# A change to a kernel

A Trainium2 kernel in raw Bass. Each change is traced through the code before it is run; then its result is given, and at the end why.

## The inputs

From the reference program:

~~~python
D_MODEL = 1024
BATCH = 1
SEQ = 512
DEPTH = 2
DEC_BATCH = 8
DEC_SEQ = 8
PAST_LEN = 2048
PAGE_SIZE = 128
D_MIX = D_MODEL
HEAD_DIM = 64
D_ATTN = D_MIX // 2
N_HEADS_A = D_ATTN // HEAD_DIM
ROPE_THETA = 500000.0
IDX_HEADS = 8
IDX_DIM = 64
TOPK_MAX = 256
Q_BLOCK = 128
D_POOL = D_MIX // 4
POOL_WINDOWS = (2, 4, 8, 16)
N_POOL_GROUPS = len(POOL_WINDOWS)
POOL_GROUP_DIM = D_POOL // N_POOL_GROUPS
POOL_STATE = max(POOL_WINDOWS) - 1
D_SGU = D_MIX - D_ATTN - D_POOL
SGU_HEADS = 4
SGU_HEAD_DIM = D_SGU // SGU_HEADS
CHUNK = 128
EPS = 1e-6
NEG_INF = -1e30
IN_SPLIT = (D_ATTN, D_ATTN, D_ATTN, IDX_HEADS * IDX_DIM, IDX_DIM, IDX_HEADS, D_ATTN,
            D_POOL, D_POOL, D_SGU, D_SGU, D_SGU)
IN_OFFSETS = tuple(int(o) for o in np.cumsum(IN_SPLIT)[:-1])
D_IN = int(sum(IN_SPLIT))
kernel_name = 'hybrid_dsa_pool_sgu_decode_step'
_drawn_inputs = setup_inputs
def setup_inputs(seed: int = 0) -> dict:
    key = jax.random.key(seed)
    ks = jax.random.split(key, 16)
    f32 = jnp.float32
    n_pages = PAST_LEN // PAGE_SIZE
    n_used = DEC_BATCH * n_pages
    n_pool = (n_used * 5) // 4
    page_table = jax.random.permutation(ks[0], n_pool)[:n_used].reshape(DEC_BATCH, n_pages).astype(jnp.int32)
    nrm = lambda k, s: jax.random.normal(k, s, f32)
    x_prompt = nrm(ks[1], (BATCH, SEQ, D_MODEL))
    x_sample = nrm(ks[2], (DEC_BATCH, DEC_SEQ, D_MODEL))
    cache_k = nrm(ks[3], (DEPTH, n_pool, PAGE_SIZE, N_HEADS_A, HEAD_DIM))
    cache_v = nrm(ks[4], (DEPTH, n_pool, PAGE_SIZE, N_HEADS_A, HEAD_DIM))
    cache_kidx = nrm(ks[5], (DEPTH, n_pool, PAGE_SIZE, IDX_DIM))
    state_pool = nrm(ks[6], (DEPTH, DEC_BATCH, POOL_STATE, D_POOL))
    norm_pre = 1.0 + 0.05 * nrm(ks[7], (DEPTH, D_MODEL))
    w_in = nrm(ks[8], (DEPTH, D_MODEL, D_IN)) * D_MODEL ** -0.5
    pool_w = nrm(ks[9], (DEPTH, N_POOL_GROUPS, POOL_GROUP_DIM, POOL_GROUP_DIM)) * POOL_GROUP_DIM ** -0.5
    pool_scale = 1.0 + 0.1 * nrm(ks[10], (DEPTH, D_POOL))
    sgu_w = nrm(ks[11], (DEPTH, SGU_HEADS, CHUNK, CHUNK)) * CHUNK ** -0.5
    sgu_b = 1.0 + 0.05 * nrm(ks[12], (DEPTH, SGU_HEADS, CHUNK))
    sgu_norm = 1.0 + 0.05 * nrm(ks[13], (DEPTH, D_SGU))
    w_out = nrm(ks[14], (DEPTH, D_MIX, D_MODEL)) * D_MIX ** -0.5
    norm_post = 1.0 + 0.05 * nrm(ks[15], (DEPTH, D_MODEL))
    return {'x_prompt': x_prompt, 'x_sample': x_sample, 'cache_k': cache_k, 'cache_v': cache_v,
            'cache_kidx': cache_kidx, 'state_pool': state_pool, 'page_table': page_table,
            'norm_pre': norm_pre, 'w_in': w_in, 'pool_w': pool_w, 'pool_scale': pool_scale,
            'sgu_w': sgu_w, 'sgu_b': sgu_b, 'sgu_norm': sgu_norm, 'w_out': w_out, 'norm_post': norm_post}
def setup_inputs(seed=0):
    import zlib
    import numpy as np
    out = dict(_drawn_inputs(seed))
    spreads = {}
    factors = {}
    for name, (base, spread) in spreads.items():
        noise = np.random.default_rng([zlib.crc32(name.encode()), seed]).standard_normal(out[name].shape)
        drawn = base * np.exp(spread * noise) if base else spread * noise
        out[name] = __import__('jax').numpy.asarray(drawn.astype(out[name].dtype))
    for name, factor in factors.items():
        out[name] = (out[name] * factor).astype(out[name].dtype)
    return out
~~~

## The kernel

This version passes the check below. Parts that the changes do not touch are left out, as marked.

~~~python
from contextlib import ExitStack
import numpy as np
import concourse.bass as bass
from concourse import mybir
F32 = mybir.dt.float32
I32 = mybir.dt.int32
BF16 = mybir.dt.bfloat16
ALU = mybir.AluOpType
ACT = mybir.ActivationFunctionType
AX_X = mybir.AxisListType.X
D = 1024
DEPTH = 2
SEQ = 512
NB, TQ = 8, 8
PAST = 2048
PAGE = 128
NPG = PAST // PAGE
H, HD = 8, 64
DA = H * HD
DP = 256
# ... lines 21 to 23 left out
EPS = 1e-6
BIG = 1e30
P = 128
NS = NB * TQ
NROW = SEQ + NS
PT_TILES = SEQ // P
ST = PT_TILES
# ... lines 31 to 36 left out
NCH = NPG // 4
BITS = 31
HK = PAST // 2
HKN = HK + NS
# ... lines 41 to 48 left out
def _pack():
    parts = []
    def add(name, a):
        a = np.asarray(a, np.float32)
        a = a.reshape(a.shape[0], -1)
        full = np.zeros((P, a.shape[1]), np.float32)
# ... lines 55 to 61 left out
    for rt in range(PT_TILES):
# ... lines 63 to 93 left out
    sp, sh, sr, sq = pr // 32, (pr // 16) % 2, (pr // TQ) % 2, pr % TQ
# ... lines 95 to 117 left out
SP_KEYS = (((2, 0), (2, 2), (3, 0), (3, 2), (2, 1), (2, 3), (3, 1)), ((2, 0), (3, 0), (2, 2), (3, 2), (2, 1), (3, 1), (2, 3), (3, 3)))
POOL_KEYS = (((0, 0), (0, 2), (1, 0), (0, 1), (0, 3), (1, 1)), ((0, 0), (0, 2), (0, 1), (0, 3)))
ACT_KEYS = (((1, 2), (3, 3), (1, 3)), ((1, 0), (1, 2), (1, 1), (1, 3)))
# ... lines 121 to 134 stand in the diff
    tiles[3 + l:3 + l] = [("z", l, "qi", ST)]
    tiles += [("z", l, "qi", 0), ("z", l, "qi", 1), ("z", l, "q", ST), ("z", l, "qi", 2), ("z", l, "qi", 3)]
    tiles += [("z", l, "q", rt) for rt in range(PT_TILES)]
# ... lines 138 to 144 left out
    slots = [([], [], [], [], []) for _ in tiles]
    FRONT, ROWS_A, COLS, ROWS_B, BACK = range(5)
    def put(n, part, *steps, layer=l):
# ... lines 148 to 158 stand in the diff
        put(0, FRONT, ("norm", 3))
        put(1, FRONT, ("xT", ST))
        put(2, FRONT, ("xT", 3))
        for n, s in enumerate(KEY_STEPS[1][4:]):
            put(n, BACK, s)
    put(at["kg", ST] + 2, FRONT, ("kis",), ("whx",))
    put(at["qi", ST] + 1, FRONT, ("qis",))
    for (name, rt), n in at.items():
        if name in ("kg", "qi", "q", "k"):
            put(n, FRONT, ("rope", "ki" if name == "kg" else name, rt))
    put(at["kg", ST], FRONT, ("wexp",))
    put(at["q", ST], FRONT, ("sgus",))
    for rt in range(PT_TILES):
        put(at["qi", rt] + 1 + (rt >= 2), FRONT, ("T", "qi", rt))
# ... lines 173 to 179 stand in the diff
    for name in ("q", "k"):
        for rt in range(PT_TILES):
            put(at[name, rt] + 2, FRONT, ("T", name, rt))
    put(14, BACK, ("silu", "ys"))
# ... lines 184 to 191 left out
    for rt in RTP:
# ... lines 193 to 195 left out
        put(n, ROWS_A if n in LOGITS_FIRST else ROWS_B, ("L", i, c))
# ... lines 197 to 199 left out
    for kind, p in PAGE_SEQ:
        for j in range(NCH):
            n = places.pop(0)
            put(n, COLS, (kind, p, j))
# ... lines 204 to 215 stand in the diff
        put(n2, part2, *[("mk", p, j) for j in range(3, NCH + 1)], ("mx", p))
        put(n3, ROWS_B, ("exp", p))
    pairs = [(i, c) for i in range(1, PT_TILES) for c in range(NC4)]
    for (n, part), (i, c) in zip(PI_PLACES, pairs):
        put(n, part, ("pi", i, c))
# ... lines 221 to 224 left out
    for i, n, a, b in ((1, 20, 0, 6), (1, 21, 6, 12), (1, 22, 12, 16), (2, 22, 0, 3), (2, 23, 3, 11), (2, 24, 11, 16),
                       (3, 24, 0, 2), (3, 25, 2, 6), (3, 26, 6, 10), (3, 27, 10, 14), (3, 28, 14, 16)):
        put(n, BACK, ("psel", i, a, b))
    put(29, BACK, ("pmask",))
    for rt in RTP:
        put(at["uv", rt], BACK, ("ln", rt))
# ... lines 231 to 238 stand in the diff
        put(n + 1, COLS, ("pl", rt))
        put(n + 2, COLS if rt == ST else FRONT, ("py", rt))
        if rt != ST:
            put(n + 3, FRONT, ("yT", rt))
    put(34, BACK, ("silu", "ga"))
    for i, n in enumerate((34, 35, 38, 42)):
# ... lines 245 to 255 stand in the diff
            put(n, FRONT, ("P2", i, c))
    last = {rt: n_out + max(m for m, o in enumerate(OUTS[l]) if o[0] == rt) for rt in RTP}
    for rt in RES[l]:
        if l + 1 == DEPTH and rt == ST:
# ... lines 260 to 273 left out
        for part in parts:
            steps += part
    return steps
STEPS = [s for l in range(DEPTH) for s in _layer(l)]
# ... lines 278 to 285 left out
PAGE_NO = {s: n for n, s in enumerate(PAGES)}
TILES_OF = {}
for _s in STEPS:
    if _s[0] == "z":
        TILES_OF.setdefault((_s[1], CHUNK[_s[2]][0]), []).append(_s)
# ... lines 291 to 299 stand in the diff
    if kind == "P2":
        return [("P",) + s[1:] + (1,)]
# ... lines 302 to 305 left out
    kind = s[0]
    if kind in ("qis", "kis", "whx", "sgus", "H", "mk", "yo", "pl", "sg", "py", "gT", "gaS", "yT"):
        return [s]
    if kind in ("xT", "L"):
# ... lines 310 to 315 left out
    bank, before, last, n = {}, {}, {2: None, 3: None, 6: None}, 0
# ... lines 317 to 348 left out
def _weights_in():
    full, count = [], [0, 0]
# ... lines 351 to 363 left out
def build(nc, x_prompt, x_sample, k_pages_t, v_pages_n, kidx_t, state_pool, page_order, norm_pre_t, w_in, pool_w,
# ... lines 365 to 368 left out
    with ExitStack() as ctx:
        def sb(name, cols, dt=F32):
            return ctx.enter_context(nc.sbuf_tensor(name, [P, cols], dt))
        def sem(name):
            return ctx.enter_context(nc.semaphore(name))
        bank = [ctx.enter_context(nc.psum_tensor(f"bank{i}", [P, 512], F32)) for i in range(8)]
        act_banks, pvp_banks, acc_bank = bank[0:2], bank[4:6], bank[7]
# ... lines 376 to 378 left out
        SCP = {1: r1[:, 0:256], 2: r1[:, 256:640], 3: r1[:, 4640:5152]}
        KIP = r1[:, 640:1152]
        MSK = r1[:, 2048:2592].bitcast(BF16)
        SC = r1[:, 2592:2592 + HKN]
# ... lines 383 to 396 left out
        r2 = sb("r2", NC4 * SEQ)
# ... lines 398 to 401 left out
        qbx = sb("qbx", NC4 * NB * 32)
# ... lines 403 to 405 left out
        ZA = za[:, :].rearrange("p (t d) -> p t d", t=5)
        ZB = zb[:, :].rearrange("p (t d) -> p t d", t=5)
        RPI = [za[:, i * 512:(i + 1) * 512] for i in range(4)]
# ... lines 409 to 411 left out
        SHN = [sh[:, i * NKEY:i * NKEY + NS] for i in range(2)]
        SHC = [sh[:, i * NKEY + NS:(i + 1) * NKEY] for i in range(2)]
# ... lines 414 to 426 left out
        YS = gr[:, 4096:5376].rearrange("p (t d) -> p t d", t=5)
        small = sb("small", 1088)
        QIS = small[:, 0:256].rearrange("p (a n) -> p a n", a=PAIRS)
        WHX = small[:, 256:512].rearrange("p (e a n) -> p e a n", e=2, a=PAIRS)
        KINT = small[:, 512:576]
        KNT = small[:, 576:832].rearrange("p (c n) -> p c n", c=NC4)
# ... lines 433 to 438 left out
        repb = sb("repb", 2 * P, BF16)
# ... lines 440 to 449 left out
        NEWMASK, LATER, QUERY = const("newmask"), const("later"), const("query", NS)
# ... lines 451 to 453 left out
        table = sb("table", NB * NPG, I32)
        wt = sb("wt", 4 * P)
# ... lines 456 to 471 left out
        SS, VAR, RSTD = stats[:, 0:16], stats[:, 16:32], stats[:, 32:48]
        bn = sb("bn", 6 + 10)
        BN6, MV = bn[:, 0:6], bn[:, 6:16].rearrange("p (t e) -> p t e", t=5)
        NB_, SM, MXP = sb("nb", 32), sb("sm", 32), sb("mxp", 32)
# ... lines 476 to 483 left out
        const_in, small_in, table_in = sem("const_in"), sem("small_in"), sem("table_in")
        gpre_in, gpost_in, ident_in = sem("gpre_in"), sem("gpost_in"), sem("identity_in")
        x_in = [sem(f"x_in{i}") for i in range(5)]
        x_back = [sem(f"x_back{i}") for i in range(5)]
        w_in_s = [sem("w_slot0_in"), sem("w_slot1_in")]
        w_first_in, root_ready, o_squared = sem("first_w_in"), sem("root_ready"), sem("out_squares_done")
# ... lines 490 to 495 stand in the diff
        ln_var, ln_root = sem("gating_var_ready"), sem("gating_sqrt_done")
        ovar_ready, ostd_in = sem("out_var_ready"), sem("out_sqrt_done")
        roped = sem("roped")
        ki_doubled = sem("indexer_keys_doubled")
        qi2_ready, wexp_ready, wt_ready = sem("qi2_ready"), sem("wexp_ready"), sem("gating_weights_ready")
        pi_full, pi_free = sem("prompt_score_banks_full"), sem("prompt_score_banks_emptied")
        s_full, s_free, s_free1 = sem("score_banks_full"), sem("score_banks_emptied"), sem("odd_score_banks_emptied")
        rs_free = sem("relu_used")
        madd_ready, pmask_ready = sem("mask_ready"), sem("prompt_mask_ready")
        group_used = sem("page_group_used")
        smax_ready, exp_done = sem("sample_max_ready"), sem("sample_exp_done")
        out_full, od_ready = sem("sample_out_full"), sem("own_heads_ready")
        vn_ready, y_ready = sem("vn_ready"), sem("gating_branch_ready")
        silu_done = sem("silu_done")
        nb_ready, p_ready, pv_done = sem("prompt_max_ready"), sem("prompt_exp_done"), sem("prompt_pv_done")
        gs_ready = sem("head_gates_ready")
        rep_ready = sem("mask_rows_ready")
# ... lines 513 to 518 stand in the diff
            return NO[s] + 1
        def act_filled(*u):
            return ACT_FULL[u]
        def act_emptied(*u):
            return ACT_NO[u] + 1
# ... lines 524 to 532 left out
        def load_keys(eng, kind, l, pair, j, arrived, halves=(0, 1)):
# ... lines 534 to 542 left out
        def keys_free(eng, l, pair):
# ... lines 544 to 546 left out
                eng.wait_ge(dve_free, max(dve_emptied("gT", l - 1, 3), dve_emptied("yT", l - 1, ST), dve_emptied("gaS", l - 1)))
            else:
                eng.wait_ge(act_full, max(act_filled("turn", l - 1, 3, j) for j in range(NCH + 1)))
# ... lines 550 to 556 stand in the diff
            load_rows(0)
            d0 = 0
# ... lines 559 to 564 stand in the diff
            for pair, j in SP_KEYS[0]:
                load_keys(sp, mybir.EngineType.SP, 0, pair, j, sp_keys_in)
            def page_nos(q, n):
                return nc.values_load_multi_w_load_instructions(
                    table[0:1, bass.ds(q, n)], engines=(mybir.EngineType.SP,), min_val=0, max_val=n_pool - 1,
                    skip_runtime_bounds_check_because="page_table names pages of the pool")[1]
            def load_groups(cache, l, nos, used):
                for gi in (0, 2):
                    if used is not None:
                        sp.wait_ge(group_used, used + gi)
# ... lines 575 to 577 left out
            for l in range(DEPTH):
# ... lines 579 to 582 left out
                for n, (phase, pair) in enumerate(PAGE_SEQ):
                    cache = k_pages_t if phase == "K" else v_pages_n
                    first = (l * len(PAGE_SEQ) + n) * NCH
                    if n == 0:
                        sp.wait_ge(s_full, done("S", l, 0, PAIRS - 1))
# ... lines 588 to 591 left out
            for rt in RES[-1]:
                sp.wait_ge(x_new, done("res", DEPTH - 1, rt))
                sp.dma_start(x_rows(y_prompt, y_sample, rt), X[rt][0:rows(rt), :]).then_inc(st_y, 16)
            sp.wait_ge(st_y, 16 * 5)
        @block.gpsimd
        def _(pool):
            n_id = CONST["query"][0] + CONST["query"][1]
            def load_w(n, g):
                l, i = divmod(n, NW)
                behind = _weight_loads(n)
                if behind[g] is not None:
                    pool.wait_ge(act_full, act_filled(*behind[g]))
# ... lines 604 to 627 left out
            def load_small(l):
# ... lines 629 to 633 left out
                pool.dma_start(stt_[0:NB * NSTATE, :], state_pool[l].rearrange("b s d -> (b s) d")).then_inc(small_in, 16)
                pool.dma_start(pscale[:, :], pool_scale[l:l + 1, :].partition_broadcast(P)).then_inc(small_in, 16)
                pool.dma_start(gsgu[:, :], sgu_norm[l:l + 1, :].partition_broadcast(P)).then_inc(small_in, 16)
                pool.dma_start(pool_sample[l, :, 0:NSTATE - TQ, :], state_pool[l, :, TQ:NSTATE, :]).then_inc(st_state, 16)
# ... lines 638 to 641 left out
            pool.dma_start(cst[:, n_id:], consts[:, n_id:]).then_inc(const_in, 16)
            pool.dma_start(bits[:, :], bit_table).then_inc(const_in, 16)
            pool.dma_start(r2[:, 0:2 * P], selectors).then_inc(const_in, 16)
            pool.wait_ge(table_in, 16)
# ... lines 646 to 649 left out
            for s in STEPS:
# ... lines 651 to 669 left out
                elif kind == "z" and s[2] == "v":
                    rt = s[3]
                    pool.wait_ge(act_free, act_emptied(*s))
# ... lines 673 to 675 left out
                elif kind == "z" and s[2:] == ("xg", PT_TILES - 1):
                    pool.wait_ge(act_free, act_emptied(*s))
                    pool.dma_start(pool_prompt[l, 0, :, :], ZA[P - NSTATE:P, PT_TILES - 1, 0:DP]).then_inc(st_xb, 16)
                elif kind == "yT" and s[2] == ST:
# ... lines 680 to 686 stand in the diff
                elif kind == "xl":
                    rt = s[2]
# ... lines 689 to 691 left out
                    else:
                        pool.wait_ge(smax_ready, done("mx", l, PAIRS - 1))
                        pool.wait_ge(act_full, act_filled("P", l, 3, NC4 - 1, 1))
# ... lines 695 to 706 left out
                elif kind == "ldsmall" and l + 1 < DEPTH:
                    pool.wait_ge(dve_free, max(dve_emptied("py", l, ST), dve_emptied("sg", l, ST)))
# ... lines 709 to 712 left out
                        keys_free(pool, l, pair)
                    load_keys(pool, mybir.EngineType.Pool, l, pair, j, pool_keys_in)
# ... lines 715 to 721 stand in the diff
                pool.wait_ge(st_x[i], 16)
        @block.scalar
        def _(act):
            def full(*u):
                act.wait_ge(act_full, act_filled(*u))
                return act_banks[ACT_NO[u] % 2]
            def copy_z(l, name, rt):
                m = rows(rt)
                if name == "kg":
                    if rt == (ST if l == 0 else 0) and l > 0:
                        act.wait_ge(st_cv, 16 * l)
# ... lines 733 to 739 stand in the diff
                elif name == "k":
                    if rt == RTO[0]:
# ... lines 742 to 755 left out
                if name == "kg":
                    if rt == ST:
# ... lines 758 to 760 left out
                        ins = copy(YS[0:m, rt, 92:DP], b[NS:2 * NS, 0:164], ACT.Copy)
                    else:
                        copy(ZB[0:m, rt, 0:HD], b[0:m, 0:HD], ACT.Copy)
                        copy(WI[0:m, rt, :], b[0:m, HD:HD + H], ACT.Copy, scale=float(H) ** -0.5)
                        ins = copy(YS[0:m, rt, :], b[0:m, 72:328], ACT.Copy)
                else:
                    dst = {"qi": ZA, "q": ZA, "k": ZB, "v": V, "uv": ZB, "ga": GA, "xg": ZA}[name]
                    if rt == ST:
                        copy(dst[0:m, rt, 0:256], b[0:NS, 0:256], ACT.Copy)
                        ins = copy(dst[0:m, rt, 256:512], b[NS:2 * NS, 0:256], ACT.Copy)
                    else:
# ... lines 772 to 778 stand in the diff
                            part = slice(t * HD, (t + 1) * HD)
                            dst = QBX[part].rearrange("p (e k) b n -> p e k b n", k=2)
                            src = b[part, 0:256].rearrange("p (e k b q) -> p e k b q", e=2, k=2, b=NB)
                            e0 = (2 * k + t) * TQ
                            ins = nc.scalar.activation(dst[:, :, k, :, e0:e0 + TQ], src[:, :, k, :, :], ACT.Copy)
                elif rt == ST:
                    ins = nc.scalar.activation(KNT, b[:, 0:256].rearrange("p (c n) -> p c n", c=NC4), ACT.Copy)
# ... lines 786 to 792 stand in the diff
                    act.wait_ge(x_in[rt], 16)
                else:
# ... lines 795 to 801 stand in the diff
                nc.scalar.activation(RSTD[0:m, rt:rt + 1], VAR[0:m, rt:rt + 1], ACT.Sqrt).then_inc(rstd_in, 1)
            def copy_turned_weights(l, p, j):
                n = NO["turn", l, p, j]
                b = full("turn", l, p, j)
# ... lines 806 to 812 left out
                nc.scalar.activation(RS[n % 2][:, 0:w], b[:, 0:w], ACT.Copy).then_inc(act_free, 1)
            def out(l, rt, j):
# ... lines 815 to 826 left out
                if rt == ST:
                    nc.scalar.activation(o[:, 0:256], b[0:NS, 0:256], ACT.Copy)
                    nc.scalar.activation(o[:, 256:512], b[NS:2 * NS, 0:256], ACT.Copy).then_inc(act_free, 1)
                else:
                    nc.scalar.activation(o, b[:, :], ACT.Copy).then_inc(act_free, 1)
                act.wait_ge(act_free, act_emptied("out", l, rt, j))
# ... lines 833 to 835 left out
            for s in STEPS:
# ... lines 837 to 839 left out
                elif kind == "keys":
                    pair, j, u = s[2:]
                    if NO[s] == 0:
                        act.wait_ge(table_in, 16)
# ... lines 844 to 850 left out
                elif kind == "kip":
# ... lines 852 to 855 left out
                    nc.scalar.activation(KIP, b[:, :], ACT.Copy).then_inc(act_free, 1)
                elif kind == "S":
# ... lines 858 to 864 left out
                    nc.scalar.activation((RSX if j < 2 else RSN)[2 * p][:, 0:w], bank[4 + 2 * (p % 2)][:, 0:w], ACT.Relu).then_inc(s_free, 1)
# ... lines 866 to 878 left out
                elif kind == "pi":
# ... lines 880 to 885 left out
                    for t in range(2):
                        ins = nc.scalar.activation(RPI[2 * (n % 2) + t][:, 0:w], pvp_banks[t][:, 0:w], ACT.Relu)
# ... lines 888 to 907 left out
                elif kind == "lnr":
                    act.wait_ge(ln_var, l + 1)
                    for rt in RTO:
                        m = rows(rt)
                        ins = nc.scalar.activation(RSTD[0:m, 5 + rt:6 + rt], VAR[0:m, 5 + rt:6 + rt], ACT.Sqrt)
                    ins.then_inc(ln_root, 1)
                elif kind == "E":
# ... lines 915 to 918 left out
                    for t in range(2):
                        z, n = SP_[2 * (m % 2) + t][:, 0:w], i * H + 2 * c + t
                        ins = nc.scalar.activation(z, z, ACT.Exp, bias=NB_[:, n:n + 1], scale=HD ** -0.5,
# ... lines 922 to 949 left out
        def _(dve):
# ... lines 951 to 955 left out
            def also(ins):
                steps[0] += 1
                ins.then_inc(step, 1)
            def full(*u):
                dve.wait_ge(dve_full, dve_filled(*u))
                return bank[DVE_BANK[u]]
# ... lines 962 to 1035 left out
            def mask_piece(l, p, j):
                dve.wait_ge(act_free, act_emptied("K", l, p, j) if j < NCH else act_emptied("snew", l, p))
                b = full("mk", l, p, j)
                part = SHC[p % 2][:, j * 512:(j + 1) * 512] if j < NCH else SHN[p % 2]
# ... lines 1040 to 1058 left out
            def norm(l, rt):
# ... lines 1060 to 1097 left out
            def row_stats(l, rt):
                m = rows(rt)
                dve.wait_ge(act_free, act_emptied("z", l, "uv", rt))
                then(nc.vector.bn_stats(BN6[0:m, :], ZB[0:m, rt, DP:2 * DP]))
                then(nc.vector.bn_aggr(MV[0:m, rt, :], BN6[0:m, :]))
                ins = nc.vector.tensor_scalar(VAR[0:m, 5 + rt:6 + rt], MV[0:m, rt, 1:2], EPS, None, ALU.add)
                if rt == RTP[-1]:
                    ins.then_inc(ln_var, 1)
# ... lines 1106 to 1115 left out
            def gate(l, rt):
                m = rows(rt)
                b = full("sg", l, rt)
                if rt == ST:
                    for h in range(4):
                        u = ZB[0:m, rt, h * HD:(h + 1) * HD]
                        ins = nc.vector.scalar_tensor_tensor(u, b[0:m, h * HD:(h + 1) * HD], sbt[0:m, 4 + h:5 + h], u, ALU.add, ALU.mult)
                    own, y = ZB[0:m, rt, 0:DP], YS[0:m, rt, :]
                else:
                    for e in range(2):
# ... lines 1126 to 1128 left out
                        ins = nc.vector.scalar_tensor_tensor(u, z, sbt[:, h:h + 1], u, ALU.add, ALU.mult)
                    own, y = (a[:, 0:PT_TILES, rt * P:(rt + 1) * P] for a in (ZB, YS))
                ins.then_inc(dve_free, 1)
                dve.wait_ge(dve_free, dve_emptied("sg", l, rt))
                dve.wait_ge(silu_done, done("silu", l, "ys"))
                nc.vector.tensor_tensor(y, y, own, ALU.mult).then_inc(y_ready, 1)
            def scale_pool(l, rt):
# ... lines 1136 to 1139 left out
                nc.vector.tensor_tensor(YP[0:m, rt, :], YP[0:m, rt, :], b[0:m, 0:DP], ALU.mult).then_inc(dve_free, 1)
# ... lines 1141 to 1158 left out
            def scale_out(l, rt, j):
                dve.wait_ge(act_free, act_emptied("out", l, rt, j))
                dve.wait_ge(gpost_in, 16 * (l + 1))
# ... lines 1162 to 1172 stand in the diff
                if kind == "norm":
                    norm(l, s[2])
                elif kind == "xT":
# ... lines 1176 to 1188 left out
                elif kind == "whx":
                    b = full(*s)
                    for t in range(2):
                        part = slice(t * HD, (t + 1) * HD)
                        src = b[part, 0:NS].rearrange("p (a e q) -> p e a q", a=PAIRS, e=2)
                        for par in range(2):
                            c0 = t * 16 + par * TQ
                            ins = nc.vector.tensor_copy(WHX[part, par, :, c0:c0 + TQ], src[:, par, :, :])
# ... lines 1197 to 1202 stand in the diff
                            QIS[part].rearrange("p a (h q) -> p h a q", h=H),
# ... lines 1204 to 1212 stand in the diff
                    b = full(*s)
                    nc.vector.tensor_tensor(WS[0:NS].rearrange("p h (b t) -> p h b t", b=NB),
                                            b[0:NS, 0:32].rearrange("p (h t) -> p h t", h=4).unsqueeze(2).to_broadcast([NS, 4, NB, TQ]),
                                            BLOCK.rearrange("p (b t) -> p b t", b=NB).unsqueeze(1).to_broadcast([NS, 4, NB, TQ]), ALU.mult)
                    nc.vector.tensor_copy(sbt[0:NS, 4:8], b[0:NS, 32:36]).then_inc(dve_free, 1)
                elif kind == "S":
                    j, p = s[2:]
                    w = 512 if j < 2 else NS
                    if j == 0 and p == 0 and l > 0:
                        dve.wait_ge(out_full, l * PAIRS)
                        dve.wait_ge(act_full, act_filled("out", l - 1, *OUTS[l - 1][-1]))
# ... lines 1224 to 1226 left out
                    nc.vector.tensor_scalar((RSX if j < 2 else RSN)[2 * p + 1][:, 0:w], bank[5 + 2 * (p % 2)][:, 0:w], 0.0, None, ALU.max)\
                        .then_inc(s_free1, 1)
                elif kind == "H":
# ... lines 1230 to 1234 left out
                    if j < 2:
                        ins = nc.vector.tensor_copy(SC[:, j * 512:(j + 1) * 512], b[:, :])
                    else:
                        ins = nc.vector.tensor_tensor(SC[:, HK:HKN], b[:, 0:NS], NEWMASK, ALU.add)
                    ins.then_inc(dve_free, 1)
# ... lines 1240 to 1257 left out
                elif kind == "pi":
# ... lines 1259 to 1262 left out
                    for t in range(2):
                        wcol = WI[:, i, 2 * c + t:2 * c + t + 1]
                        z = RPI[2 * (n % 2) + t][:, 0:w]
                        if c == 0 and t == 0:
                            ins = nc.vector.tensor_scalar(SCP[i], z, wcol, None, ALU.mult)
                        else:
                            ins = nc.vector.scalar_tensor_tensor(SCP[i], z, wcol, SCP[i], ALU.mult, ALU.add)
                        if t == 0 or c == NC4 - 1:
                            then(ins)
                        else:
                            ins.then_inc(rs_free, 1)
# ... lines 1274 to 1290 left out
                elif kind == "gT":
# ... lines 1292 to 1296 left out
                    ins = nc.vector.tensor_tensor(y, y, pvp_banks[i % 2][:, :].rearrange("p (c n) -> p c n", c=NC4), ALU.mult)
                    ins.then_inc(dve_free, 1)
# ... lines 1299 to 1320 left out
                elif kind == "gaS":
                    b = full(*s)
                    dve.wait_ge(dve_free, dve_emptied("yo", l, PAIRS - 1))
# ... lines 1324 to 1329 left out
        def _(pe):
            def act_bank(*u):
                n = ACT_NO[u]
# ... lines 1333 to 1338 stand in the diff
                    last_s[s[1]] = NO[s] + 1
            def dve_bank(*u):
# ... lines 1341 to 1343 left out
                if DVE_BANK[u] == 6:
                    pe.wait_ge(s_free, last_s[DVE_SCORED[u]])
                    pe.wait_ge(s_free1, last_s[DVE_SCORED[u]])
# ... lines 1347 to 1356 left out
            def project_tile(l, name, rt):
# ... lines 1358 to 1363 left out
                pe.wait_ge(dve_free, dve_emptied("xT", l, rt, 1))
# ... lines 1365 to 1370 left out
                mm.then_inc(act_full, 1)
            def k_step(l, p, j):
                s = PAGE_NO["K", l, p, j]
                bk = act_bank("K", l, p, j)
                for u in range(2):
# ... lines 1376 to 1380 left out
                    for k in range(2):
                        for par in range(2):
# ... lines 1383 to 1386 left out
                                               tile_position=(0, r0), skip_group_check=True)
                            if k == 1:
# ... lines 1389 to 1395 stand in the diff
                            r0 = par * NS + e * 32
                            mm = pe.matmul(bk[r0:r0 + 32, 0:NS], QBX[:, 2 * e + k, 2 * p + par, :],
                                           KNT[:, 2 * e + k, :], start=(k == 0), stop=(k == 1),
                                           tile_position=(0, r0), skip_group_check=True)
                mm.then_inc(act_full, 1)
            def v_step(l, p, j):
                n = NO["turn", l, p, j]
                pe.wait_ge(act_free, act_emptied("turn", l, p, j))
# ... lines 1404 to 1423 left out
                else:
                    pe.wait_ge(act_free, act_emptied("z", l, "v", ST))
# ... lines 1426 to 1432 left out
            def turn(l, p, j):
# ... lines 1434 to 1442 left out
                t.then_inc(act_full, 1)
            def scores(l, j, p):
# ... lines 1445 to 1460 left out
                for par in range(2):
                    part = slice(par * HD, (par + 1) * HD)
# ... lines 1463 to 1478 left out
            def pooled(l, rt):
                m = rows(rt)
                b = dve_bank("pl", l, rt)
                pe.wait_ge(act_free, act_emptied("z", l, "xg", rt))
# ... lines 1483 to 1505 left out
            def prompt_values(l, i, c):
                m = NO["PV", l, i, c]
                pe.wait_ge(act_free, act_emptied(*_last_turned(l, i, c)))
                if c == 0:
                    pe.wait_ge(act_free, act_emptied("z", l, "v", i))
# ... lines 1511 to 1524 left out
            pe.wait_ge(init_done, 1)
            for s in STEPS:
                kind, l = s[:2]
                if kind == "xT":
                    rt = s[2]
                    m = rows(rt)
                    pe.wait_ge(xn_ready, done("norm", l, rt))
# ... lines 1532 to 1537 left out
                elif kind == "z":
                    project_tile(*s[1:])
                elif kind == "T":
# ... lines 1541 to 1551 stand in the diff
                    for rt in range(PT_TILES):
                        t = pe.transpose(b[:, rt * P:(rt + 1) * P], ZB[:, rt, 128:256], IDENT)
                    t.then_inc(act_full, 1)
# ... lines 1555 to 1568 left out
                elif kind == "sgus":
                    b = dve_bank(*s)
                    pe.wait_ge(const_in, 48)
# ... lines 1572 to 1581 left out
                elif kind == "pi":
                    i, c = s[2:]
                    w = (i + 1) * P
# ... lines 1585 to 1591 stand in the diff
                        part = slice(t * HD, (t + 1) * HD)
                        mm = pe.matmul(pvp_banks[t][:, 0:w], QIT[part, c, i * P:(i + 1) * P], KIP[part, 0:w], start=True, stop=True)
# ... lines 1594 to 1600 stand in the diff
                elif kind == "mk":
                    p, j = s[2:]
                    b = dve_bank(*s)
# ... lines 1604 to 1618 left out
                        mm = pe.matmul(b[:, c * 32:(c + 1) * 32], OD[p % 2][:, c * P:(c + 1) * P], TARGET, start=True, stop=True)
                    mm.then_inc(dve_full, 1)
                elif kind == "L":
# ... lines 1622 to 1628 stand in the diff
                        pe.matmul(b[:, 0:w], QT[part, c, i * P:(i + 1) * P], KT[part, c, 0:w], start=True, stop=True).then_inc(dve_full, 1)
                elif kind == "P":
                    i, c = s[2:]
# ... lines 1632 to 1638 left out
                    tr.then_inc(act_full, 1)
                elif kind == "P2":
# ... lines 1641 to 1645 left out
                    tr.then_inc(act_full, 1)
# ... lines 1647 to 1661 left out
                elif kind == "sg":
# ... lines 1663 to 1673 left out
                    else:
                        pe.wait_ge(vn_ready, max(done("vn", l, t) for t in range(PT_TILES)))
# ... lines 1676 to 1747 left out
        args.append(nc.dram_tensor(name, a.shape, _mybir.dt.from_np(a.dtype), kind="ExternalInput").ap())
# ... lines 1749 to 1754 left out
~~~

## The check

Each version is built for the chip and then run in the instruction-level simulator with its race detector on. The run must end, and the outputs must be finite and agree with the reference within bounds. A version can fail by a data race, a semaphore race, a deadlock, NaN or inf, wrong values, a read of memory that it has not written, or a refusal by the build. The simulator fills memory that was never written with NaN and refuses most reads of bytes that still belong to an earlier tile.

## Change 1, to the kernel above

~~~diff
--- before.py
+++ after.py
@@ -121,14 +121,14 @@
 KEY_STEPS = [[("keys", pair, j, u) for pair, j in ACT_KEYS[l] for u in range(2)] for l in range(DEPTH)]
 def keys_asked(queue, l, odd):
     return sum(8 for n in range(l + 1) for _, j in queue[n] if j % 2 == odd)
-LOGITS_FIRST = (25, 26, 28, 32, 34, 35, 36, 39)
+LOGITS_FIRST = (25, 26, 27, 28, 32, 34, 35, 36, 39)
 TURNS_AT = ((20, 0, 0, (0,)), (20, 4, 0, (1,)), (21, 4, 0, (2,)), (22, 4, 0, (3,)), (23, 0, 0, (4,)),
             (27, 4, 1, (0,)), (29, 4, 1, (1,)), (30, 4, 1, (2,)), (31, 4, 1, (4, 3)),
             (36, 4, 2, (0,)), (37, 4, 2, (1,)), (38, 0, 2, (2,)), (39, 4, 2, (4, 3)),
             (40, 4, 3, (0,)), (41, 4, 3, (1,)), (42, 4, 3, (2,)), (43, 4, 3, (4, 3)))
-MASKS_AT = ((0, (18, 4), (19, 0), 19), (1, (20, 0), (20, 4), 21), (2, (29, 4), (30, 0), 30), (3, (36, 4), (37, 0), 37))
+MASKS_AT = ((0, (18, 4), (19, 0), 19), (1, (20, 0), (20, 4), 21), (2, (29, 4), (30, 0), 30), (3, (36, 0), (37, 0), 37))
 PLACES = [10, 11, 12, 13, 14, 16, 17, 18, 20, 21, 22, 23, 24, 25, 26, 27, 28, 30, 31, 32] + list(range(33, 45))
-PI_PLACES = [(n, part) for n in (18, 19, 20, 21, 22) for part in (1, 3)] + [(23, 1), (24, 3)]
+PI_PLACES = [(18, 1), (18, 3), (19, 1)] + [(n, part) for n in (20, 21, 22, 23) for part in (1, 3)] + [(24, 3)]
 def _layer(l):
     tiles = [("z", l, "kg", rt) for rt in range(PT_TILES)]
     tiles[3 * l:3 * l] = [("z", l, "kg", ST)]
@@ -148,11 +148,10 @@
         slots[n][part].extend((s[0], layer) + s[1:] for s in steps)
     pre = []
     if l == 0:
-        pre = [("norm", 0, ST), ("norm", 0, 0), ("xT", 0, ST), ("xT", 0, 0)]
-        put(0, FRONT, ("norm", 1), ("norm", 2))
-        put(1, FRONT, ("xT", 1), ("norm", 3))
-        put(2, FRONT, ("xT", 2))
-        put(3, FRONT, ("xT", 3))
+        pre = [("norm", 0, ST), ("norm", 0, 0), ("xT", 0, ST), ("xT", 0, 0), ("norm", 0, 1), ("norm", 0, 2)]
+        put(0, FRONT, ("xT", 1), ("norm", 3))
+        put(1, FRONT, ("xT", 2))
+        put(2, FRONT, ("xT", 3))
         for n, s in zip((1, 2, 2, 3, 3, 4), KEY_STEPS[0]):
             put(n, BACK, s)
     else:
@@ -173,7 +172,7 @@
     s0 = 6
     put(s0, BACK, *[("S", j, p) for j in (0, 2) for p in range(PAIRS)], ("H", 0), ("H", 2), *[("S", 1, p) for p in range(PAIRS)])
     put(at["kg", 3] + 2, FRONT, ("kip",))
-    put(s0 - 1, FRONT, ("wt",))
+    put(s0 + 1, FRONT, ("wt",))
     put(s0 + 1, COLS, ("H", 1))
     put(at["q", ST] + 1, FRONT, ("T", "q", ST))
     put(at["k", ST] + 2, ROWS_A, ("T", "k", ST))
@@ -204,12 +203,13 @@
             if kind == "V":
                 if j == NCH - 1:
                     put(n, COLS, ("V", p, NCH), ("od", p))
-                    put(n + 1 + (p < 2), FRONT, ("yo", p))
+                    put(n + 1 + (p == 1), FRONT, ("yo", p))
             elif j == NCH - 1 and p >= 2:
                 put(n, COLS, ("snew", p))
-    put(17, COLS, ("snew", 0), ("snew", 1))
+    put(17, COLS, ("snew", 0))
+    put(18, COLS, ("snew", 1))
     for n, part, p, js in TURNS_AT:
-        if (n, part) != (38, FRONT):
+        if (n, part) not in ((20, FRONT), (38, FRONT)):
             put(n, part, *[("turn", p, j) for j in js])
     for p, (n, part), (n2, part2), n3 in MASKS_AT:
         put(n, part, *[("mk", p, j) for j in range(3)])
@@ -231,8 +231,7 @@
     put(30, FRONT, ("lnr",))
     put(30, BACK, ("vn", 0), ("vn", 1))
     put(31, BACK, ("vn", 2), ("vn", 3), ("vn", ST))
-    put(32, FRONT, ("sg", 0))
-    put(34, FRONT, ("sg", 1))
+    put(34, FRONT, ("sg", 0), ("sg", 1))
     put(37, COLS, ("sg", ST))
     for rt in RTP:
         n = at["xg", rt]
@@ -245,11 +244,11 @@
         put(n, BACK, ("gs", i))
     for i, n in enumerate((35, 38, 42, 44)):
         put(n, FRONT, ("gT", i))
-    put(38, BACK, ("xl", 0), ("xl", 1), ("gpost",))
+    put(40, BACK, ("xl", 0), ("xl", 1), ("gpost",))
     put(44, BACK, ("xl", 2), ("xl", ST), ("xl", 3), ("ldsmall",))
     put(45, ROWS_A, ("yT", ST), ("gaS",))
     for n, part, p, js in TURNS_AT:
-        if (n, part) == (38, FRONT):
+        if (n, part) in ((20, FRONT), (38, FRONT)):
             put(n, part, *[("turn", p, j) for j in js])
     for (i, c), n in zip(HPAIRS, heads[1:] + [42]):
         if i >= 2:
@@ -291,9 +290,10 @@
     elif _s[0] == "out":
         TILES_OF.setdefault((_s[1], len(CHUNKS) + _s[3]), []).append(_s)
 CHUNK_OF = {t: n for n, ts in TILES_OF.items() for t in ts}
+EARLY_T = {s: n for n, s in enumerate(s for s in STEPS if s[0] == "T" and (s[2] != "k" or s[3] == ST))}
 def _act_uses(s):
     kind, l = s[:2]
-    if kind in ("z", "T", "kip", "K", "snew", "turn", "out"):
+    if kind in ("z", "kip", "K", "snew", "turn", "out") or kind == "T" and s not in EARLY_T:
         return [s]
     if kind == "P":
         return [s + (0,)]
@@ -490,6 +490,8 @@
         sp_keys_in, pool_keys_in, act_keys_in = ([sem(f"{q}_{h}_indexer_keys_in") for h in ("even", "odd")] for q in ("sp", "pool", "act"))
         group_in = [sem(f"page_group{i}_in") for i in range(4)]
         act_full, act_free = sem("act_bank_full"), sem("act_bank_emptied")
+        t_full, t_free = sem("turn_bank_full"), sem("turn_bank_emptied")
+        idle_ready = sem("zeros_ready")
         dve_full, dve_free = sem("dve_bank_full"), sem("dve_bank_emptied")
         init_done, pw_zeroed = sem("init_done"), sem("pool_w_zeroed")
         sq_done, var_ready, rstd_in, xn_ready = (sem(n) for n in ("squares_done", "var_ready", "sqrt_done", "xn_ready"))
@@ -513,6 +515,7 @@
         x_new = sem("x_new")
         step = sem("vector_step")
         st_k, st_v, st_ki, st_xb, st_cv = (sem(n) for n in ("k_stored", "v_stored", "ki_stored", "xb_stored", "cv_stored"))
+        st_xs = sem("sample_xb_stored")
         st_state, st_y = sem("state_stored"), sem("y_stored")
         st_x = [sem(f"x{i}_stored") for i in range(5)]
         def done(*s):
@@ -550,7 +553,6 @@
                 eng.wait_ge(dve_full, dve_filled("yo", l - 1, 3))
         @block.sync
         def _(sp):
-            sp.dma_start(table[0:1, :], page_order).then_inc(table_in, 16)
             def load_rows(rt):
                 sp.dma_start(X[rt][0:rows(rt), :], x_rows(x_prompt, x_sample, rt)).then_inc(x_in[rt], 16)
             load_rows(ST)
@@ -559,6 +561,7 @@
             for c0, w in CHUNKS[0][1]:
                 sp.dma_start(W[0][:, :, d0:d0 + w], w_in[0][:, c0:c0 + w].rearrange("(k p) n -> p k n", p=P)).then_inc(w_first_in, 16)
                 d0 += w
+            sp.dma_start(table[0:1, :], page_order).then_inc(table_in, 16)
             for rt in range(1, PT_TILES):
                 load_rows(rt)
             sp.wait_ge(table_in, 16)
@@ -680,7 +683,7 @@
                     pool.wait_ge(act_free, act_emptied("z", l, "xg", ST))
                     for b in range(NB):
                         pool.dma_start(pool_sample[l, b, NSTATE - TQ:NSTATE, :],
-                                       ZA[b * TQ:(b + 1) * TQ, ST, 0:DP]).then_inc(st_xb, 16)
+                                       ZA[b * TQ:(b + 1) * TQ, ST, 0:DP]).then_inc(st_xs, 16)
                 elif kind == "sg" and s[2] == ST:
                     pool.wait_ge(vn_ready, done("vn", l, ST))
                     pool.dma_start(chunkv_sample[l].rearrange("b t d -> (b t) d"), ZB[0:NS, ST, DP:2 * DP]).then_inc(st_cv, 16)
@@ -715,7 +718,8 @@
             pool.wait_ge(st_k, 16 * 5 * DEPTH)
             pool.wait_ge(st_v, 16 * 5 * DEPTH)
             pool.wait_ge(st_ki, 16 * 5 * DEPTH)
-            pool.wait_ge(st_xb, 16 * 9 * DEPTH)
+            pool.wait_ge(st_xb, 16 * DEPTH)
+            pool.wait_ge(st_xs, 16 * NB * DEPTH)
             pool.wait_ge(st_state, 16 * DEPTH)
             pool.wait_ge(st_cv, 16 * DEPTH)
             for i in range(5):
@@ -733,7 +737,7 @@
                         act.wait_ge(x_new, done("res", l - 1, RES[l - 1][-1]))
                 elif name == "qi":
                     if rt == ST and l > 0:
-                        act.wait_ge(st_xb, 16 * 9 * l)
+                        act.wait_ge(st_xs, 16 * NB * l)
                 elif name == "q":
                     if rt == ST:
                         act.wait_ge(qi2_ready, l + 1)
@@ -772,7 +776,12 @@
                         ins = copy(dst[0:m, rt, :], b[:, :], ACT.Copy)
                 ins.then_inc(act_free, 1)
             def copy_turned(l, name, rt):
-                b = full("T", l, name, rt)
+                s = ("T", l, name, rt)
+                if s in EARLY_T:
+                    act.wait_ge(t_full, EARLY_T[s] + 1)
+                    b = pvp_banks[EARLY_T[s] % 2]
+                else:
+                    b = full(*s)
                 if name == "q" and rt == ST:
                     for t in range(2):
                         for k in range(2):
@@ -786,7 +795,7 @@
                 else:
                     dst = {"qi": QIT, "q": QT, "k": KT}[name]
                     ins = nc.scalar.activation(dst[:, :, rt * P:(rt + 1) * P], b[:, :].rearrange("p (c n) -> p c n", c=NC4), ACT.Copy)
-                ins.then_inc(act_free, 1)
+                ins.then_inc(t_free if s in EARLY_T else act_free, 1)
             def norm(l, rt):
                 m = rows(rt)
                 if l == 0:
@@ -795,7 +804,7 @@
                     act.wait_ge(x_new, done("res", l - 1, rt))
                     act.dma_start(x_mid[rt * P:rt * P + m, :], X[rt][0:m, :]).then_inc(st_x[rt], 16)
                     act.wait_ge(dve_full, dve_filled("pl", l - 1, 3))
-                    act.wait_ge(st_xb, 16 * 9 * l)
+                    act.wait_ge(st_xb, 16 * l)
                     act.wait_ge(o_squared, sum(s[0] == "out" for s in STEPS[:STEPS.index(("norm", l, rt))]))
                 nc.scalar.activation(JUNK[0:m, :], X[rt][0:m, :], ACT.Square, accum_out=SS[0:m, rt:rt + 1]).then_inc(sq_done, 1)
                 act.wait_ge(var_ready, done("norm", l, rt))
@@ -1162,11 +1171,12 @@
                 half = slice(j * 512, (j + 1) * 512)
                 also(nc.vector.tensor_tensor(OG[:, half], OB[NO["res", l, rt] % 2][0:NS, half], GPOST[0:NS, half], ALU.mult))
             nc.vector.memset(VAR[:, 15:16], 1.0).then_inc(root_ready, 1)
+            nc.vector.memset(qbx[:, 0:512], 0.0).then_inc(idle_ready, 1)
             nc.vector.memset(pw[:, :], 0.0).then_inc(pw_zeroed, 1)
             nc.vector.memset(small[:, 256:512], 0.0)
             for a in (ws[NS:P, :], za[NS:P, ST * 512:], zb[NS:P, ST * 512:], vt[NS:P, ST * DA:]):
                 nc.vector.memset(a, 0.0)
-            nc.vector.memset(qbx[:, :], 0.0).then_inc(init_done, 1)
+            nc.vector.memset(qbx[:, 512:], 0.0).then_inc(init_done, 1)
             dve.wait_ge(init_done, 1)
             for s in STEPS:
                 kind, l = s[:2]
@@ -1197,6 +1207,9 @@
                     ins.then_inc(dve_free, 1)
                 elif kind == "qis":
                     b = full(*s)
+                    if l == 0:
+                        dve.wait_ge(const_in, 48)
+                        also(nc.vector.tensor_copy(repb[:, :], r2[:, 0:2 * P]))
                     for t in range(2):
                         part = slice(t * HD, (t + 1) * HD)
                         ins = nc.vector.tensor_copy(
@@ -1204,9 +1217,6 @@
                             b[part, :].rearrange("p (h a t q) -> p h a t q", h=H, a=PAIRS, t=2)[:, :, :, t, :])
                     ins.then_inc(dve_free, 1)
                 elif kind == "wt":
-                    if l == 0:
-                        dve.wait_ge(const_in, 48)
-                        also(nc.vector.tensor_copy(repb[:, :], r2[:, 0:2 * P]))
                     dve.wait_ge(small_in, 16 * 7 * (l + 1))
                     nc.vector.tensor_tensor(WT, WT, UPPER.unsqueeze(1).to_broadcast([P, 4, P]), ALU.mult).then_inc(wt_ready, 1)
                 elif kind == "sgus":
@@ -1333,6 +1343,9 @@
                 if n >= 2:
                     pe.wait_ge(act_free, n - 1)
                 return act_banks[n % 2]
+            pe.wait_ge(idle_ready, 1)
+            for _ in range(7):
+                pe.matmul(acc_bank[:, :], qbx[:, 0:P], qbx[:, 0:512], start=True, stop=True)
             last_s = {}
             for s in STEPS:
                 if s[0] == "S":
@@ -1389,7 +1402,7 @@
                                 mm.then_inc(group_used, 1)
             def new_keys(l, p):
                 bk = act_bank("snew", l, p)
-                pe.wait_ge(act_free, act_emptied("T", l, "k", ST))
+                pe.wait_ge(t_free, EARLY_T["T", l, "k", ST] + 1)
                 for k in range(2):
                     for par in range(2):
                         for e in range(2):
@@ -1541,11 +1554,18 @@
                     name, rt = s[2:]
                     z = {"qi": ZA, "q": ZA, "k": ZB}[name]
                     m = rows(rt)
-                    b = act_bank(*s)
+                    if s in EARLY_T:
+                        b = pvp_banks[EARLY_T[s] % 2]
+                        pe.wait_ge(s_free, last_s[l])
+                        pe.wait_ge(s_free1, last_s[l])
+                        if EARLY_T[s] >= 2:
+                            pe.wait_ge(t_free, EARLY_T[s] - 1)
+                    else:
+                        b = act_bank(*s)
                     pe.wait_ge(roped, done("rope", l, name, rt))
                     for c in range(NC4):
                         t = pe.transpose(b[:, c * m:(c + 1) * m], z[0:m, rt, c * P:(c + 1) * P], IDENT[0:m, 0:m])
-                    t.then_inc(act_full, 1)
+                    t.then_inc(t_full if s in EARLY_T else act_full, 1)
                 elif kind == "kip":
                     b = act_bank(*s)
                     pe.wait_ge(ki_doubled, max(KI_NO[l, r] for r in range(PT_TILES)) + 1)
@@ -1585,7 +1605,8 @@
                     if NO[s] % 12 == 0:
                         pe.wait_ge(s_free, last_s[l])
                         pe.wait_ge(s_free1, last_s[l])
-                        pe.wait_ge(act_free, max([act_emptied("kip", l)] + [act_emptied("T", l, "qi", r) for r in range(PT_TILES)]))
+                        pe.wait_ge(act_free, act_emptied("kip", l))
+                        pe.wait_ge(t_free, EARLY_T["T", l, "k", ST] + 1)
                     if NO[s] > 0:
                         pe.wait_ge(pi_free, NO[s])
                     for t in range(2):
@@ -1594,7 +1615,7 @@
                     mm.then_inc(pi_full, 1)
                 elif kind == "K":
                     if s[2:] == (0, 0):
-                        pe.wait_ge(act_free, act_emptied("T", l, "q", ST))
+                        pe.wait_ge(t_free, EARLY_T["T", l, "q", ST] + 1)
                     k_step(*s[1:])
                 elif kind == "snew":
                     new_keys(*s[1:])
@@ -1622,7 +1643,8 @@
                     i, c = s[2:]
                     w = (i + 1) * P
                     if c == 0:
-                        pe.wait_ge(act_free, max(act_emptied("T", l, "q", i), act_emptied("T", l, "k", i)))
+                        pe.wait_ge(t_free, EARLY_T["T", l, "q", i] + 1)
+                        pe.wait_ge(act_free, act_emptied("T", l, "k", i))
                     for t in range(2):
                         part = slice(t * HD, (t + 1) * HD)
                         b = dve_bank(*s, t)
~~~

### Trace

1. The hunks, in order.
- Tables: `LOGITS_FIRST` gains 27; the p=3 mask pieces move from (36,4) to (36,0); `PI_PLACES` is re-spaced.
- `pre` and slots 0 to 3: `norm` 1, 2 and 3 and the `xT` steps 1, 2 and 3 come earlier. `wt` moves from slot 5 to 7. `yo` 0 moves one slot earlier. `snew` 1 moves from 17 to 18. The turn at (20, FRONT) is put later within its slot. `sg` 0 moves from 32 to 34. `xl` 0, 1 and `gpost` move from 38 to 40.
- `EARLY_T`: most turned tiles leave `act_banks` for `pvp_banks` (banks 4 and 5), with new semaphores `t_full` and `t_free`.
- `idle_ready`: seven zero matmuls into bank 7 from `qbx[:, 0:512]`, whose memset is split.
- `st_xs` is split from `st_xb`. The table load moves behind the first weights. The `repb` copy moves from `wt` to `qis`.

2. Slot numbers. For l=0 the tiles are kg ST, kg 0, kg 1, qi ST, kg 2, kg 3, qi 0 (6), qi 1 (7), q ST (8), qi 2 (9), qi 3 (10), q 0 to 3 (11 to 14). For l=1 the first six differ in order and the rest match. Turns: qi 0 at 7, qi 1 at 8, q ST at 9, qi 2 at 11, qi 3 at 12, q 0 to 3 at 13 to 16. The position of k ST is left out, but it follows q 3, so its turn is at 17 ROWS_A or later. That makes ten early turns per layer, with k ST last.

3. Can a turn hit bank 4 or 5 while scores are live? `S` runs at slot 6 BACK, before the first turn at 7. Each early turn waits `pe.wait_ge(s_free, last_s[l])` and the same on `s_free1`. ScalarE empties banks 4 and 6 and VectorE empties 5 and 7, so both are covered. In layer 1 the same waits stand after that layer's `S` matmuls, which already reused banks 4 and 5 after layer 0's PV and gT. The score-side guard for that is in left-out lines and is not changed.

4. The two-bank ring. Turn n uses bank 4 + n%2. n=0 and n=1 have no ring wait. n=2 waits t_free >= 1, which is copy 0. n=9 waits >= 8, copy 7. n=10 waits >= 9, copy 8; n=19 waits >= 18, copy 17. ScalarE waits `t_full >= n+1` and adds one to `t_free`. PE and ScalarE both walk STEPS, so the numbering agrees and one producer feeds each semaphore.

5. The next user of the banks is `pi`, first at (18,1). At `NO[s] % 12 == 0` it waits `t_free >= EARLY_T["T", l, "k", ST] + 1`. k ST is the layer's last early turn, so all ten copies are out, including the QIT data that `pi` reads. If the k ST turn lay after (18,1), this wait could not be met. The kernel's old `snew` 0 at 17 COLS also waited for that turn on the same queue, so it must come by 17 ROWS_A. That closes it.

6. Are the readers of turned data rewired? K waits on q ST. `new_keys` waits on k ST, which comes later and covers QBX too. L waits `t_free` for q and `act_free` for k 0 to 3, which stay in `_act_uses`. Overwriting ZA by q rt needs the qi rt turn to be finished: the ScalarE copy of qi 0 (slot 7) waits `t_full` before the q 0 copy at slot 11; qi 3 at 12 precedes q 3 at 14. The same holds for k ST before uv rewrites ZB. A left-out `act_emptied("T", ...)` on an early turn would be a key error; no printed line has one.

7. Zero matmuls. `memset(qbx[:, 0:512])` increments `idle_ready`, and PE waits for it before reading. qbx has 4*8*32 = 1024 columns, so the two memsets cover it. Output [128,512] fp32 is exactly bank 7. Could the ScalarE write of QBX race with these reads? It waits on `t_full` for q ST, issued on PE much later, and the Trainium skill's TensorE page has matmuls complete in program order. Bank 7 is next written by PE itself with `S`. No reader sits between.

8. `repb` copy: it reads `r2[:, 0:2 * P]` after `const_in` reaches 48. If r2 holds a turned array, slot 7 would overwrite it, while `qis` is at slot 4, earlier than before. The pool queue issues the three loads before its `table_in` wait, and SP issues the table load with no wait in front of it. No cycle appears. `wt` at 7 still precedes `sgus` at 8.

9. Stores. `st_xb` now has one DMA per layer and `st_xs` eight. Waits are 16*l, 128*l, and at the end 16*DEPTH and 16*NB*DEPTH, all full totals. The `qi` ST copy, which rewrites ZA's ST tile, waits `st_xs`. `norm` of layer 1 now waits only the prompt store. Does JUNK overlap the ST tile? Its definition is left out, so this stays open.

10. `pi` places: 3 + 8 + 1 = 12, matching 3*4 pairs. i=1 ends at (20,1), before `psel` at 20 BACK; i=2 ends at (22,1), before 22 BACK; i=3 ends at (24,3), before 24 BACK. All are in time.

11. PLACES holds 32 slots, eight phases of four. The turn slots fit K0 10 to 13, K1 14, 16, 17, 18, V0 20 to 23, K2 24 to 27, V1 28, 30, 31, 32, K3 33 to 36, V2 37 to 40, V3 41 to 44. `mk` 3 pieces 0 to 2 at 36 FRONT need K3 0 to 2 (33 to 35): present. Pieces 3 and 4 at 37 FRONT need K3 3 and `snew` 3 at 36 COLS: present. `snew` 1 at 18 precedes its piece at (20,4). Turn 0 at the end of 20 FRONT still precedes V0 0 at 20 COLS, and exp 0 is at 19.

12. Norm order: ST, 0, xT ST, xT 0, norm 1, norm 2, xT 1, norm 3, xT 2, xT 3 is the old relative order, so slot reuse is the same. The x loads are issued without depending on compute.

13. `yo` 0 goes to 24 FRONT, after `od` 0 at 23 COLS. Its destination is left out. `sg` 0 joins `sg` 1, which already stood at 34 and which any `yT` also needs. The `xl` steps come later, so their loads only start later, and no printed pool wait before them depends on `res`.

14. Weighing. No certain fault was met. The riskiest new access is the turned tiles in banks 4 and 5, closed by the `s_free`/`s_free1` waits before them and the `t_free` wait before `pi`. The remaining doubts are JUNK's extent and `yo` 0's destination. The forecast is a pass.

Verdict before the run: it passes the check (chance of passing: 80 in 100).

### Result

The version passed the check. It also gave the right result on a Trainium2 chip.

## Why change 1 passed

A near version failed with a data race:

~~~text
RaceCondition: Single-core race (core 0)
READ(r2) without proper synchronization with prior op WRITE(r2) which is Activation instruction #68, but this READ is only synchronized with Activation instructions through #67.
Prior Instruction I-6031 : ACT Activation wait:S[turn_bank_full]>=1 out=[dt.float32@r2_set:[[2048, 128], [512, 4], [1, 128]]] in=[dt.float32@bank4_set:[[512, 128], [1, 512]], 0, 1, 0] func=ActivationFunctionType.Copy  update:S[turn_bank_emptied]++1
Current Instruction I-7544 : DVE TensorCopy wait:S[const_in]>=48 out=[dt.bfloat16@repb_set:[[256, 128], [1, 256]]] in=[dt.float32@r2_set:[[2048, 128], [1, 256]]]  update:S[vector_step]++1
~~~

From that version to this one:

~~~diff
--- before.py
+++ after.py
@@ -1208,4 +1208,7 @@
                 elif kind == "qis":
                     b = full(*s)
+                    if l == 0:
+                        dve.wait_ge(const_in, 48)
+                        also(nc.vector.tensor_copy(repb[:, :], r2[:, 0:2 * P]))
                     for t in range(2):
                         part = slice(t * HD, (t + 1) * HD)
@@ -1215,7 +1218,4 @@
                     ins.then_inc(dve_free, 1)
                 elif kind == "wt":
-                    if l == 0:
-                        dve.wait_ge(const_in, 48)
-                        also(nc.vector.tensor_copy(repb[:, :], r2[:, 0:2 * P]))
                     dve.wait_ge(small_in, 16 * 7 * (l + 1))
                     nc.vector.tensor_tensor(WT, WT, UPPER.unsqueeze(1).to_broadcast([P, 4, P]), ALU.mult).then_inc(wt_ready, 1)
~~~

The change could most easily have broken at the early read of `r2[:, 0:2 * P]`, where the selectors are staged. The first early turn, `("T", 0, "qi", 0)`, is copied by ScalarE over r2.

In this version the `repb` copy sits in `qis`, slot 4. VectorE's `S` work follows in slot 6. PE's turn in slot 7 waits `pe.wait_ge(s_free1, last_s[l])`, which that `S` work increments, and only then fills the bank and increments `t_full`. ScalarE waits `act.wait_ge(t_full, EARLY_T[s] + 1)` before writing. VectorE's queue is strict FIFO (skill page), so the read comes before the write.

The near version kept the copy in `wt`. Change 1 had moved `wt` to `put(s0 + 1, FRONT, ("wt",))`, slot 7, behind that turn in the same part and after the `S` work. Nothing then ordered the two. The message names exactly this pair: I-6031, waiting `turn_bank_full` >= 1 and writing r2 from bank4, and I-7544, the copy into repb, waiting only `const_in` >= 48. That wait covers the loads, not ScalarE.

Before the change `wt` stood at slot 5, ahead of the `S` work and the turn. PE's `roped` wait for qi 0 likely ordered it; rope's body is left out. The deciding rule is from the message: a read needs synchronization with the other engine's write.

The trace in hindsight. Step 8 came nearest to the real risk: it asked whether a turned array lies in r2 and put the read at slot 4 against the write at slot 7. It named no wait that joins VectorE to ScalarE, so the closure was only half made. Step 3 quoted the `s_free1` wait, but for banks 4 and 5 alone. The message settles that r2 does hold the turned array.

Step 2's place for the k ST turn, step 7's claim that no reader of bank 7 sits between, and the phase order in step 11 rest partly on left-out lines. The pass settles, for the simulator, the doubts about JUNK in step 9 and the `yo` 0 destination in step 13. The correct chip result is a separate run.

To carry over. When a schedule change moves a read of staged data in a reused buffer, find the next engine that overwrites those bytes and trace a semaphore chain from the read to that write; a wait on the load that filled the buffer does not protect it.
